# A change to a kernel

A Trainium2 kernel in raw Bass. Each change is traced through the code before it is run; then its result is given, and at the end why.

## The inputs

From the reference program:

~~~python
D_MODEL = 1024
BATCH = 1
SEQ = 128
DEPTH = 2
DEC_BATCH = 1
DEC_SEQ = 256
PAST_LEN = 128
GRID_W = 64
N_MOD = 6
EPS = 1e-6
POOL_WIDTH = 256
POOL_GROUPS = 4
POOL_GROUP_CH = POOL_WIDTH // POOL_GROUPS
POOL_WINDOWS = (2, 4, 8, 16)
SSD_WIDTH = 256
SSD_HEAD_DIM = 64
SSD_HEADS = SSD_WIDTH // SSD_HEAD_DIM
SSD_GROUPS = 2
SSD_STATE = 128
SSD_CONV = 5
SSD_CHUNK = 128
SSD_CONV_CH = SSD_WIDTH + 2 * SSD_GROUPS * SSD_STATE
ATT_HEADS = 4
ATT_HEAD_DIM = 64
ATT_QK = 2 * ATT_HEAD_DIM
ATT_V = 2 * ATT_HEAD_DIM
ATT_WIDTH = ATT_HEADS * ATT_V
Q_BLOCK = 128
ROPE_THETA = 10000.0
MIX_WIDTH = POOL_WIDTH + SSD_WIDTH + ATT_WIDTH
IN_COLS = POOL_WIDTH + SSD_WIDTH + SSD_CONV_CH + 2 * SSD_HEADS + 2 * ATT_HEADS * ATT_QK + ATT_HEADS * ATT_V
PEER_HEADS = 8
PEER_KEYS = 128
PEER_EXPERTS = PEER_KEYS * PEER_KEYS
PEER_TOPK = 16
PEER_QDIM = 256
PEER_HALF = PEER_QDIM // 2
PEER_BLOCK = 128
kernel_name = "hybrid_pool_ssd_diffattn_peer_dit_step"
~~~

The reference program's inputs, by name, type and shape:

~~~text
x_prompt: float32 [1, 128, 1024]
x_sample: float32 [1, 256, 1024]
cache_attn_k: float32 [1, 2, 128, 4, 128]
cache_attn_v: float32 [1, 2, 128, 4, 128]
state_ssd_fwd: float32 [1, 2, 4, 64, 128]
state_ssd_bwd: float32 [1, 2, 4, 64, 128]
c: float32 [1, 1024]
c_ctx: float32 [1024]
mod_w: float32 [2, 1024, 6144]
mod_b: float32 [2, 6144]
norm1_w: float32 [2, 1024]
norm2_w: float32 [2, 1024]
w_in: float32 [2, 1024, 2824]
pool_w: float32 [2, 4, 64, 64]
pool_scale: float32 [2, 256]
ssd_conv_w: float32 [2, 768, 5]
ssd_conv_b: float32 [2, 768]
ssd_A_log: float32 [2, 2, 4]
ssd_dt_bias: float32 [2, 2, 4]
ssd_D: float32 [2, 2, 4]
ssd_norm_w: float32 [2, 256]
attn_lambda: float32 [2, 4, 64]
attn_subln_w: float32 [2, 128]
w_out: float32 [2, 1024, 1024]
peer_wq: float32 [2, 1024, 2048]
peer_keys: float32 [2, 2, 8, 128, 128]
peer_u: float32 [2, 16384, 1024]
peer_v: float32 [2, 16384, 1024]
final_norm_w: float32 [1024]
~~~

## The kernel

This version passes the check below. Parts that the changes do not touch are left out, as marked.

~~~python
from contextlib import ExitStack
import numpy as np
import concourse.bass as bass
from concourse import mybir
ALU = mybir.AluOpType
ACT = mybir.ActivationFunctionType
F32 = mybir.dt.float32
U32 = mybir.dt.uint32
AX_X = mybir.AxisListType.X
P = 128
D = 1024
DB = D // P
DEPTH = 2
EPS = 1e-6
POOL_WINDOWS = (2, 4, 8, 16)
GRID_W = 64
SSD_HEADS = 4
CONV_BLOCKS = 6
TAPS = 5
ATT_HEADS = 4
ATT_SCALE = 64 ** -0.5
PEER_HEADS = 8
TOPK = 16
EXPERTS = 128 * 128
PICKS = PEER_HEADS * TOPK
CHUNK = 512
BANKS = 4
RING = 10
UNIT = 4
LOT = 64
SHARE = 16
QUAD = 32
LAG = 19
GAP = 3
CELLS = ((0, 1, 16), (1, 1, 8), (2, 2, 5), (4, 4, 3), (8, 8, 1))
PACKED = sum(rows * columns for _, rows, columns in CELLS)
NEG = -1e30
RANK = 1024.0
LOWEST = -3.0e38
STEPS = 2 * DEPTH
W_SLOTS = 2
W_PLACES = 3
MOD_ORDER = (2, 3, 0, 1, 4, 5, 8, 9, 6, 7, 10, 11)
MOD_SCALES = (2, 3, 8, 9)
MOD_FIRST, MOD_LAST = (2, 4, 10), (1, 7, 11)
MOD_AT = {"summed": (4,), "states": (5,), "scanned": (8,), ("head", 0): (9,), ("head", 1): (6,), ("head", 2): (7,),
          "late": (10, 11)}
def rows_at(j):
    before = [] if j in MOD_FIRST else [MOD_ORDER[MOD_ORDER.index(j) - 1]]
    return before + ([j] if j in MOD_LAST else [])
W_IN = {"pz": (0, 512), "xb0": (512, 512), "xb1": (1024, 264), "q": (1288, 512), "k": (1800, 512), "v": (2312, 512)}
def shape_constants():
    j, i = np.arange(P)[:, None], np.arange(P)[None, :]
    parts = {
# ... lines 55 to 58 left out
        "iota": np.tile(RANK * np.arange(TOPK, dtype=np.float32), (P, 1)),
# ... lines 60 to 72 left out
    parts["lam"] = np.tile(np.array([lam_init + [1.0 - x for x in lam_init]]), (P, 1))
# ... lines 74 to 88 left out
    def __init__(self, sems, known):
        self.sems, self.known, self.reached, self.total = sems, known, {}, {}
    def mark(self, name, *key, n=1):
        self.total[name] = self.total.get(name, 0) + n
        self.reached[name, *key] = self.total[name]
        return self.sems[name], n
    def after(self, name, *key):
        if not self.known:
            return self.sems[name], 1
        return self.sems[name], self.known[name, *key]
EVENTS = """indexed consts_in x_in cond_in cond_ready par_in par_ready bias_in
# ... lines 100 to 103 left out
def build_pass(nc, io, where, known):
    jobs, events = known or ({}, {})
    stack = ExitStack()
    with stack:
        def sb(name, cols, dt=F32, rows=P):
            return stack.enter_context(nc.sbuf_tensor(name, [rows, cols], dt))
        sems = {n: stack.enter_context(nc.semaphore(n)) for n in EVENTS}
        for n in range(BANKS):
            sems["psum_full", n] = stack.enter_context(nc.semaphore(f"psum_full{n}"))
            sems["psum_taken", n] = stack.enter_context(nc.semaphore(f"psum_taken{n}"))
        w_landed = [stack.enter_context(nc.semaphore(f"w_landed{n}")) for n in range(W_PLACES)]
        row_landed = [stack.enter_context(nc.semaphore(f"row_landed{n}")) for n in range(RING + W_SLOTS * DB * CHUNK // D + 33)]
        u_used = stack.enter_context(nc.semaphore("u_used"))
        v_used = stack.enter_context(nc.semaphore("v_used"))
        M = Marks(sems, events)
        mark, after = M.mark, M.after
# ... lines 120 to 129 left out
        mod_rows = sb("mod_rows", CHUNK)
# ... lines 131 to 140 left out
        psum = [stack.enter_context(nc.psum_tensor(f"psum{n}", [P, CHUNK], F32)) for n in range(BANKS)]
        acc = [stack.enter_context(nc.psum_tensor(f"acc{n}", [P, CHUNK], F32)) for n in range(2)]
        h_kept = stack.enter_context(nc.psum_tensor("h_kept", [P, D], F32))
        def c(name, a=0, n=None):
            at, size = where[name]
            return const[:, at + a:at + (size if n is None else a + n)]
# ... lines 147 to 149 left out
        def region(at, n):
            return work[:, at:at + n]
        class Layout:
            pass
        def blocks_of(at, b, n):
            return region(at, b * n).rearrange("p (b n) -> p b n", b=b)
        def latent_layout():
            L = Layout()
# ... lines 158 to 191 left out
        def context_layout(early):
            L = Layout()
# ... lines 194 to 247 left out
        def of_layer(layer):
            return slice(QUAD * layer, QUAD * layer + 24)
        def dots_at(k, t):
            return (sum(st.T for st in steps[:k]) + t) % 2 * PICKS
        vw_places = [held[:, :] for held in vw] + [region(16384 + i * CHUNK, CHUNK) for i in range(2)]
        def vw_of(k, t, q):
            return vw_places[q % (4 if k == STEPS - 1 else 2)]
        def job(pe, *key):
            n = len(numbers)
            numbers[key] = n
            if n >= BANKS:
                pe.wait_ge(sems["psum_taken", n % BANKS], n // BANKS)
            return psum[n % BANKS]
        def number(key):
            return jobs.get(key, 0)
        def bank(*key):
            return psum[number(key) % BANKS]
        def made(*key):
            n = numbers.get(key, number(key))
            return sems["psum_full", n % BANKS], 1
        def full(*key):
            return sems["psum_full", number(key) % BANKS], number(key) // BANKS + 1
        def take(*key):
            took.append(key)
            return sems["psum_taken", number(key) % BANKS], 1
        def taken(*key):
            return sems["psum_taken", number(key) % BANKS], number(key) // BANKS + 1
        class Step:
            def __init__(self, k):
                self.k, self.layer, self.s = k, k // 2, 1 - k % 2
                self.first = k % 2 == 0
                self.lat = self.s == 0
                self.T = 2 - self.s
                self.X = 2 * self.s
                self.N = P * self.T
                self.NK = self.N + (P if self.lat else 0)
                self.early = k == 1
                self.L = layouts[k]
        steps = [Step(k) for k in range(STEPS)]
        chunks = []
        for st in steps:
            k, last = st.k, st.T - 1
            if st.first:
                chunks += [(("mod", st.layer, j), ("mod", st.layer, j)) for j in MOD_ORDER[:4]]
            if not st.early:
                chunks += [(("q", k), ("q", k, last)), (("k", k), ("k", k, last))]
            chunks += [(("v", k), ("v", k, last)),
                       (("xb1", k), ("xb", k, 5)), (("xb0", k), ("xb", k, 3)), (("pz", k), ("pz", k, last))]
            if st.first:
                chunks += [(("mod", st.layer, j), ("mod", st.layer, j)) for j in MOD_ORDER[4:10]]
            chunks += [(("wo", k, cc), ("wo", k, last, cc)) for cc in range(2)]
            chunks += [(("wq", k, cc), ("pq", k, 4 * cc + 3)) for cc in range(4)]
            if k + 1 < STEPS and steps[k + 1].early:
                chunks += [((name, k + 1), (name, k + 1, steps[k + 1].T - 1)) for name in "qk"]
            if st.first:
                chunks += [(("mod", st.layer, j), ("mod", st.layer, j)) for j in MOD_ORDER[10:]]
        chunk_no = {key: n for n, (key, _) in enumerate(chunks)}
        w_places = [held[:, :] for held in wring] + [region(10288, DB * CHUNK)]
# ... lines 306 to 313 left out
        def chunk_line(*key):
            return w_places[w_place[chunk_no[key]]][:, 0:DB * W_IN.get(key[0], (0, CHUNK))[1]]
        def chunk(*key):
            return chunk_line(*key).rearrange("p (b n) -> p b n", b=DB)
        def chunk_landed(*key):
            n = chunk_no[key]
            return w_landed[w_place[n]], 16 * w_filled[n]
        plans = gather_plans(steps)
        stream, after_step = [], {}
        for k, plan in enumerate(plans):
            for name, events in plan.items():
                if name is None:
                    after_step[k] = len(stream)
                stream += [(kind, ek, t, r) for kind, ek, t, i in events if kind in "uv"
                           for r in range(i * UNIT, (i + 1) * UNIT)]
        first_v = next(key for key in stream if key[0] == "v")
        row_no = {key: n for n, key in enumerate(stream)}
        slots = [held[:, :] for held in rows]
        extra = []
        def spare(views, first, last):
            extra.append((range(len(slots), len(slots) + len(views)), first, last))
            slots.extend(views)
        beside_context = [region(10288 + i * D, D) for i in range(7)]
        spare(beside_context, after_step[STEPS - 3], row_no["u", STEPS - 2, 0, 0])
        left_free = [region(i * D, D) for i in range(10)]
        spare(left_free, after_step[STEPS - 2], row_no["u", STEPS - 2, 0, 0])
        spare([wring[i][:, j * D:(j + 1) * D] for i in range(W_SLOTS) for j in range(DB * CHUNK // D)],
              row_no["u", STEPS - 1, 0, 0], len(stream))
        spare([region(i * D, D) for i in range(16)], after_step[STEPS - 1], len(stream))
        slot_of, held_before, filled, last_in = [], {}, {}, {}
        for n in range(len(stream)):
            free = list(range(RING)) + [i for which, first, last in extra if first <= n < last for i in which]
            slot = min(free, key=lambda i: last_in.get(i, -1))
            slot_of.append(slot)
            held_before[n] = last_in.get(slot)
            last_in[slot] = n
            filled[n] = filled.get(held_before[n], 0) + 1
        left_by = {after_step[STEPS - 3]: ("picked", STEPS - 3, 1),
                   after_step[STEPS - 2]: ("picked", STEPS - 2, 0),
                   after_step[STEPS - 1]: ("picked", STEPS - 1, 1)}
        counts = {"u": 0, "v": 0}
        used_after = {}
        for key in stream:
            counts[key[0]] += 1
            used_after[key] = counts[key[0]]
        def row(*key):
            n = row_no[key]
            return slots[slot_of[n]], row_landed[slot_of[n]], 16 * filled[n]
        block = stack.enter_context(nc.Block())
        @block.sync
        def _(sp):
            def load(dst, src, name, *key):
                sp.dma_start(dst, src).then_inc(*mark(name, *key, n=16))
            def load_chunk(*key):
                n = chunk_no[key]
                if w_before[n] is not None:
                    sp.wait_ge(*full(*chunks[w_before[n]][1]))
                kind = key[0]
                if kind == "mod":
                    src, at, width = io["mod_w"][key[1]], key[2] * CHUNK, CHUNK
                elif kind in ("wo", "wq"):
                    src, at, width = io["w_out" if kind == "wo" else "peer_wq"][key[1] // 2], key[2] * CHUNK, CHUNK
                else:
                    src, (at, width) = io["w_in"][key[1] // 2], W_IN[kind]
                sp.dma_start(chunk_line(*key), src[:, DB * at:DB * (at + width)]).then_inc(w_landed[w_place[n]], 16)
            def load_params(layer):
                if layer:
                    last = steps[2 * layer - 1]
                    sp.wait_ge(*taken("pm", last.k, 1))
                    sp.wait_ge(*taken("oT", last.k, last.T - 1))
                load(par[:, 0:456], io["params"][layer], "par_in", layer)
            def modulation(layer, order):
                for j in order:
                    load_chunk("mod", layer, j)
# ... lines 388 to 395 left out
            for st in steps:
# ... lines 397 to 431 left out
                else:
                    sp.wait_ge(*taken("v", k, 0))
                    sp.dma_start(io["new_v"][0, layer].rearrange("n h d -> n (h d)"), st.L.v_nat[0])\
                      .then_inc(*mark("newv", layer, n=16))
                    modulation(layer, MOD_ORDER[4:10])
                load_chunk("wo", k, 0)
# ... lines 438 to 456 left out
            for st in steps[-2:]:
# ... lines 458 to 463 left out
                for t in range(st.T):
                    sp.wait_ge(*after("y_ready", st.k, t))
                    dst = io["y_sample"][0, t * P:(t + 1) * P, :] if st.lat else io["y_prompt"][0]
                    sp.dma_start(dst, x[st.X + t][:, :]).then_inc(*mark("y_out", st.k, t, n=16))
            sp.wait_ge(*after("y_out", STEPS - 1, steps[-1].T - 1))
            sp.wait_ge(*after("newk", DEPTH - 1))
            sp.wait_ge(*after("newv", DEPTH - 1))
            sp.wait_ge(*after("states_out", DEPTH - 1))
        @block.gpsimd
        def _(pool):
            for n, (kind, k, t, r) in enumerate(stream):
                col = (steps[k].X + t) * PICKS
                if kind == "u" and r == 0:
                    pool.wait_ge(*after("indexed", k, t))
                if kind == "v" and r == 0:
                    pool.wait_ge(*after("picked", k, t))
                if n in left_by:
                    pool.wait_ge(*after(*left_by[n]))
                if held_before[n] is not None:
                    before = stream[held_before[n]]
                    pool.wait_ge(u_used if before[0] == "u" else v_used, used_after[before])
                table, at = (io["peer_u"], idx) if kind == "u" else (io["peer_v"], vidx)
                nc.gpsimd.indirect_dma_start(
                    slots[slot_of[n]], None, table,
                    bass.IndirectOffsetOnAxis(ap=at[:, col + r:col + r + 1], axis=0))\
                    .then_inc(row_landed[slot_of[n]], 16)
        @block.tensor
        def _(pe):
            mm, tr = nc.tensor.matmul, nc.tensor.transpose
            def modulation(layer, order):
                if layer == 0 and order[0] == MOD_ORDER[0]:
                    pe.wait_ge(*after("consts_in"))
                    pe.wait_ge(*after("cond_ready"))
                for j in order:
                    p = job(pe, "mod", layer, j)
                    pe.wait_ge(*chunk_landed("mod", layer, j))
                    w = chunk("mod", layer, j)
                    for b in range(DB):
                        g = b % 4 * QUAD
                        ins = mm(p[g:g + QUAD, :], cond3[:, b, :], w[:, b, :], start=(b < 4), stop=(b >= 4))
                    ins.then_inc(*made("mod", layer, j))
                    for done in rows_at(j):
                        add_groups(layer, done)
                    yield ("mod", j)
            def add_groups(layer, j):
                p = job(pe, "modr", layer, j)
                pe.wait_ge(*taken("mod", layer, j))
                mm(p[of_layer(layer), :], c("rows_of", 22 - 2 * j, 24), mod_part, start=True, stop=True)\
                    .then_inc(*made("modr", layer, j))
            def widen(st, vec, name):
                for half in range(2):
                    p = job(pe, name, st.k, vec, half)
                    at = QUAD * st.layer + 2 * (2 * vec + half) + st.s
                    mm(p[:, :], ident[of_layer(st.layer), at:at + 1].broadcast_to([24, P]), mod_rows[of_layer(st.layer), :],
                       start=True, stop=True).then_inc(*made(name, st.k, vec, half))
            def widen_first(st):
                pe.wait_ge(*after("mod_whole", st.layer, 0))
                widen(st, 1, "mod_a")
                widen(st, 0, "mod_b")
            def widen_second(st):
                pe.wait_ge(*after("mod_whole", st.layer, 1))
                widen(st, 2, "mod_g1")
                widen(st, 4, "mod_a")
                widen(st, 3, "mod_b")
            def modulate_at(st, point):
                if st.first:
                    for _ in modulation(st.layer, MOD_AT[point]):
                        pass
            def turn_h(st, which, only=None):
                name = ("hT1", "hT2")[which]
                for t in range(st.T) if only is None else (only,):
                    pe.wait_ge(*after(("h1", "h2")[which], st.k, t))
                    for half in range(2):
                        p = job(pe, name, st.k, t, half)
                        for i in range(4):
                            b = 4 * half + i
                            ins = tr(p[:, i * P:(i + 1) * P], hn[st.X + t][:, b * P:(b + 1) * P], ident)
                        ins.then_inc(*made(name, st.k, t, half))
            def project(st, name, n, slot=0, key=None):
                k = st.k
                key = key or (name, k)
                pe.wait_ge(*chunk_landed(*key))
                w = chunk(*key)
                for t in range(st.T):
                    jk = (name, k, t)
                    p = job(pe, *jk)
                    for b in range(DB):
                        ins = mm(p[:, 0:n], st.L.hT[0][:, b, t * P:(t + 1) * P], w[:, b, slot:slot + n],
                                 start=(b == 0), stop=(b == DB - 1))
                    ins.then_inc(*made(*jk))
            def conv_project(st, blocks, key):
                pe.wait_ge(*chunk_landed(*key))
                w = chunk(*key)
                for i, bb in enumerate(blocks):
                    p = job(pe, "xb", st.k, bb)
                    for b in range(DB):
                        ins = mm(p[:, 0:st.N], w[:, b, i * P:(i + 1) * P], st.L.hT[0][:, b, 0:st.N],
                                 start=(b == 0), stop=(b == DB - 1))
                    ins.then_inc(*made("xb", st.k, bb))
            def opening(st):
                k, T = st.k, st.T
                yield "start"
                widen_first(st)
                yield "h"
                turn_h(st, 0)
                pe.wait_ge(*taken("hT1", k, T - 1, 1))
                project(st, "q", CHUNK)
                yield ("in", 0)
                project(st, "k", CHUNK)
                yield ("in", 1)
            def dense(st):
                k, T, N = st.k, st.T, st.N
                project(st, "v", CHUNK)
                yield ("in", 2)
                yield "rope"
                project(st, "dt", 8, slot=256, key=("xb1", k))
                conv_project(st, range(4, 6), ("xb1", k))
                yield ("in", 3)
                conv_project(st, range(4), ("xb0", k))
                yield ("in", 4)
                yield "dt"
                project(st, "pz", CHUNK)
                yield ("in", 5)
                p = job(pe, "cum", k)
# ... lines 588 to 685 left out
                def scores_of(t, h):
                    for m in range(2):
                        p = job(pe, "s", k, t, h, m)
                        mm(p[:, 0:st.NK], st.L.qT[64 * m:64 * m + 64, h, t * P:(t + 1) * P], st.L.kT[64 * m:64 * m + 64, h, 0:st.NK],
                           start=True, stop=True).then_inc(*made("s", k, t, h, m))
# ... lines 691 to 759 left out
                modulate_at(st, "late")
            def gather(kind, k, t, i):
                if kind == "s" and t == 0 and i == PICKS // SHARE - 1:
                    pe.wait_ge(*taken("modr", steps[k].layer, MOD_ORDER[-1]))
                    widen(steps[k], 5, "mod_g2")
                if kind != "v":
                    return
                if i == 0 and ("v", k, t, 0) != first_v:
                    pe.wait_ge(*after("acc_free", *previous_tile(steps, k, t)))
                r = i * UNIT
# ... lines 770 to 773 left out
                for _, landed, count in four:
                    pe.wait_ge(landed, count)
                for half in range(2):
                    for j in range(4):
                        at = (r + j) % SHARE * QUAD
                        ins = mm(acc[half][QUAD * j:QUAD * (j + 1), :], w[:, at:at + QUAD],
                                 four[j][0][:, half * CHUNK:(half + 1) * CHUNK], start=(r == 0), stop=(r + 4 == PICKS))
                        if half:
                            ins.then_inc(v_used, 1)
            run_beside(steps, plans, lambda layer: modulation(layer, MOD_ORDER[:4]), opening, dense, gather)
        @block.scalar
        def _(act):
            A = nc.scalar.activation
            def take_rows(layer, j):
                n = MOD_ORDER.index(j)
                if n or layer:
                    act.wait_ge(*full("modr", *((layer, MOD_ORDER[n - 1]) if n else (layer - 1, MOD_ORDER[-1]))))
                if layer and not n:
                    act.wait_ge(*after("picked", 2 * layer - 1, steps[2 * layer - 1].T - 1))
                act.wait_ge(*full("mod", layer, j))
                A(mod_part, bank("mod", layer, j)[:, :], ACT.Copy).then_inc(*take("mod", layer, j))
            def widen(st, vec, name, dst):
                for half in range(2):
                    act.wait_ge(*full(name, st.k, vec, half))
                    ins = A(dst[:, half * CHUNK:(half + 1) * CHUNK], bank(name, st.k, vec, half)[:, :], ACT.Copy)
                    ins.then_inc(*take(name, st.k, vec, half))
            def widen_first(st):
                if st.k:
                    act.wait_ge(*after("h2", st.k - 1, steps[st.k - 1].T - 1))
                widen(st, 1, "mod_a", mod_a)
                widen(st, 0, "mod_b", mod_b)
            def widen_second(st):
                if st.k:
                    act.wait_ge(*after("x_mid", st.k - 1, steps[st.k - 1].T - 1))
                widen(st, 2, "mod_g1", mod_g1)
                act.wait_ge(*after("h1", st.k, st.T - 1))
                widen(st, 4, "mod_a", mod_a)
                widen(st, 3, "mod_b", mod_b)
            def modulation(layer):
                for j in MOD_ORDER[:4]:
                    take_rows(layer, j)
                    yield ("mod", j)
            def modulate_at(st, point):
                if st.first:
                    for j in MOD_AT[point]:
                        take_rows(st.layer, j)
            def carry(dst, src, *key, scale=1.0):
                act.wait_ge(*full(*key))
                A(dst, src, ACT.Copy, scale=scale).then_inc(*take(*key))
            def square(st, which, only=None):
                for t in range(st.T) if only is None else (only,):
                    if which == 0:
                        if st.k == 0:
                            act.wait_ge(*after("x_in", 2))
                        elif st.k == 1:
                            act.wait_ge(*after("x_in", 1))
                        else:
                            act.wait_ge(*after("x_new", st.k - 2, t))
                    else:
                        act.wait_ge(*after("x_mid", st.k, t))
                    A(hn[st.X + t][:, :], x[st.X + t][:, :], ACT.Square, accum_out=ss[:, t:t + 1])\
                        .then_inc(*mark("ss", st.k, which, t))
            def turn_h(st, which, only=None):
                name = ("hT1", "hT2")[which]
                for t in range(st.T) if only is None else (only,):
                    for half in range(2):
                        carry(st.L.hT[which][:, 4 * half:4 * half + 4, t * P:(t + 1) * P],
                              bank(name, st.k, t, half)[:, :].rearrange("p (b n) -> p b n", b=4), name, st.k, t, half)
            def opening(st):
                k, T = st.k, st.T
                square(st, 0)
                yield "start"
                widen_first(st)
                yield "h"
                turn_h(st, 0)
                if k and st.lat:
                    act.wait_ge(*after("newv", st.layer))
                for name, where_to in (("q", 0), ("k", 512)):
                    for t in range(T):
                        carry(st.L.qk[t][:, where_to:where_to + 512], bank(name, k, t)[:, :], name, k, t)
                    yield ("in", where_to // 512)
            def dense(st):
                k, T, N = st.k, st.T, st.N
                for t in range(T):
                    carry(st.L.v_nat[t], bank("v", k, t)[:, :], "v", k, t)
                yield ("in", 2)
                yield "rope"
                for t in range(T):
                    carry(dtraw[:, 8 * t:8 * t + 8], bank("dt", k, t)[:, 0:8], "dt", k, t)
                for b in (4, 5):
                    carry(st.L.xraw[:, b, 2:2 + N], bank("xb", k, b)[:, 0:N], "xb", k, b)
                yield ("in", 3)
                for b in range(4):
                    carry(st.L.xraw[:, b, 2:2 + N], bank("xb", k, b)[:, 0:N], "xb", k, b)
                yield ("in", 4)
                if st.first:
# ... lines 870 to 926 left out
                def exps(i):
                    t, h = heads[i]
                    act.wait_ge(*after("mx", k, t, h))
                    for m in range(2):
                        A(st.L.prob[i % 2][m][:, 0:st.NK], bank("s", k, t, h, m)[:, 0:st.NK], ACT.Exp,
                          bias=mx[i % 2][:, m:m + 1], scale=ATT_SCALE,
                          accum_out=sums[i % 2][:, m:m + 1]).then_inc(*take("s", k, t, h, m))
# ... lines 934 to 954 left out
                if not st.lat:
                    act.wait_ge(*after("newv", st.layer))
                turn_h(st, 1)
                for b in range(16):
# ... lines 959 to 972 left out
                modulate_at(st, "late")
            def gather(kind, k, t, i):
                if kind == "s" and t == 0 and i == PICKS // SHARE - 1:
                    if k:
                        act.wait_ge(*after("x_new", k - 1, steps[k - 1].T - 1))
                    widen(steps[k], 5, "mod_g2", mod_g2)
                if kind != "g":
                    return
                at = dots_at(k, t) + i * LOT
                act.wait_ge(*after("act_done", k, t, i))
                A(dots[:, at:at + LOT], dots[:, at:at + LOT], ACT.Gelu_apprx_tanh).then_inc(*mark("gelu", k, t, i))
            act.wait_ge(*after("cond_in"))
            A(cond[:, :], cond[:, :], ACT.Silu).then_inc(*mark("cond_ready"))
            run_beside(steps, plans, modulation, opening, dense, gather)
        @block.vector
        def _(dve):
            V = nc.vector
            done = [0]
            def d(ins):
                done[0] += 1
                ins.then_inc(sems["v_step"], 1)
            def settle():
                dve.wait_ge(sems["v_step"], done[0])
# ... lines 996 to 1018 left out
            def take_rows(layer, j):
                lane = of_layer(layer)
                for done in rows_at(j):
                    if layer == 0 and done == MOD_ORDER[0]:
                        dve.wait_ge(*after("bias_in"))
                    dve.wait_ge(*full("modr", layer, done))
                    V.tensor_tensor(mod_rows[lane, :], mod_rows[lane, :], bank("modr", layer, done)[lane, :], ALU.add)\
                        .then_inc(*take("modr", layer, done))
                    dve.wait_ge(*taken("modr", layer, done))
                    for n in range(2):
                        if done == MOD_LAST[n]:
# ... lines 1030 to 1032 left out
                            dve.wait_ge(*after("mod_whole", layer, n))
            def modulation(layer):
                for j in MOD_ORDER[:4]:
                    take_rows(layer, j)
                    yield ("mod", j)
            def modulate_at(st, point):
                if st.first:
                    for j in MOD_AT[point]:
                        take_rows(st.layer, j)
            def modulate(st, which, only=None):
                name = ("h1", "h2")[which]
                for t in range(st.T) if only is None else (only,):
                    dve.wait_ge(*after("ss", st.k, which, t))
                    inverse_rms(rstd[:, t:t + 1], ss[:, t:t + 1], D)
                    h = hn[st.X + t][:, :]
                    dve.wait_ge(*taken("mod_a", st.k, 4 if which else 1, 1))
                    d(V.scalar_tensor_tensor(h, x[st.X + t][:, :], rstd[:, t:t + 1], mod_a[:, :], ALU.mult, ALU.mult))
                    settle()
                    dve.wait_ge(*taken("mod_b", st.k, 3 if which else 0, 1))
                    V.tensor_tensor(h, h, mod_b[:, :], ALU.add).then_inc(*mark(name, st.k, t))
# ... lines 1053 to 1067 left out
            def regroup(make, to, at, n):
                for j in range(4):
                    for m in range(4):
                        make(to[QUAD * m:QUAD * (m + 1), at + j:at + n:4], j, m)
            def choose(st, t):
# ... lines 1073 to 1137 left out
                dve.wait_ge(*after("indexed", k, t))
                regroup(lambda out, j, m: d(V.tensor_copy(out, idx[QUAD * j:QUAD * (j + 1), at + m:at + PICKS:4])),
                        vidx, at, PICKS)
                bv = st.L.best_v.rearrange("p (h k) -> p h k", h=PEER_HEADS)
# ... lines 1142 to 1147 left out
                d(V.tensor_reduce(e_sum, bv, AX_X, ALU.add))
                settle()
                d(V.reciprocal(e_sum, e_sum))
                settle()
                V.tensor_tensor(gates[:, at:at + PICKS].rearrange("p (h k) -> p h k", h=PEER_HEADS), bv,
                                e_sum.unsqueeze(2).broadcast_to([P, PEER_HEADS, TOPK]), ALU.mult)\
                    .then_inc(*mark("picked", k, t))
                dve.wait_ge(*after("picked", k, t))
                yield ("exp", t)
            def opening(st):
                yield "start"
                modulate(st, 0)
                yield "h"
                yield ("in", 0)
                yield ("in", 1)
            def dense(st):
                k, T, N = st.k, st.T, st.N
                yield ("in", 2)
                if st.lat:
                    for t in range(T):
                        dve.wait_ge(*taken("q", k, t))
                        dve.wait_ge(*taken("k", k, t))
                        q4 = st.L.qk[t].rearrange("p (u x s i) -> p u x s i", u=16, x=2, s=2)
                        r4 = st.L.rope_tmp.rearrange("p (u x s i) -> p u x s i", u=16, x=2, s=2)
                        sin = c("sin", 64 * t, 64).rearrange("p (x s i) -> p x s i", x=2, s=2)
# ... lines 1173 to 1175 left out
                        settle()
                        q3 = st.L.qk[t].rearrange("p (u i) -> p u i", u=16)
                        d(V.tensor_tensor(q3, q3, c("cos", 64 * t, 64).unsqueeze(1).broadcast_to([P, 16, 64]), ALU.mult))
                        settle()
                        V.tensor_tensor(st.L.qk[t], st.L.qk[t], st.L.rope_tmp, ALU.add).then_inc(*mark("rope", k, t))
                        dve.wait_ge(*after("rope", k, t))
                yield "rope"
# ... lines 1183 to 1276 left out
                    V.tensor_tensor(st.L.enter1, st.L.enter1, bank("st", k)[:, :], ALU.add).then_inc(*take("st", k))
# ... lines 1278 to 1331 left out
                def row_max(i):
                    t, h = heads[i]
                    for m in range(2):
                        dve.wait_ge(*full("s", k, t, h, m))
                        d(V.reduce_max(mx[i % 2][:, m:m + 1], bank("s", k, t, h, m)[:, 0:st.NK], AX_X))
                    settle()
                    V.tensor_scalar(mx[i % 2], mx[i % 2], -ATT_SCALE, None, ALU.mult).then_inc(*mark("mx", k, t, h))
# ... lines 1339 to 1390 left out
            def share(k, t, q):
# ... lines 1392 to 1399 left out
                V.tensor_tensor(vw_of(k, t, q).rearrange("p (g t) -> p g t", t=QUAD),
                                c("quad").unsqueeze(1).broadcast_to(wide),
                                wv[:, q * SHARE:(q + 1) * SHARE].unsqueeze(2).broadcast_to(wide), ALU.mult)\
                    .then_inc(*mark("vw", k, t, q))
            def gather(kind, k, t, i):
                st = steps[k]
                n = st.X + t
# ... lines 1407 to 1452 left out
                        d(V.tensor_tensor(ss[:, 3:4], ss[:, 2:3], ss[:, 3:4], ALU.add))
                        settle()
                        inverse_rms(rstd[:, 3:4], ss[:, 3:4], D)
                        dve.wait_ge(*after("fw_in", k))
                        V.scalar_tensor_tensor(x[n][:, :], x[n][:, :], rstd[:, 3:4], (mod_a if st.lat else hn[st.X])[:, :],
                                               ALU.mult, ALU.mult).then_inc(*mark("y_ready", k, t))
                        dve.wait_ge(*after("y_ready", k, t))
                    dve.sem_inc(*mark("acc_free", k, t))
            dve.wait_ge(*after("consts_in"))
            run_beside(steps, plans, modulation, opening, dense, gather)
    assert sorted(map(str, took)) == sorted(map(str, numbers)), "each psum job is taken once"
    return numbers, M.reached
def previous_tile(steps, k, t):
    if t:
        return k, t - 1
    return k - 1, steps[k - 1].T - 1
def pauses_of(st):
    T = st.T
    names = []
    if st.first and st.k:
        names += [(("mod", j), 8) for j in MOD_ORDER[:4]]
    if not st.early:
        names += [("start", 0), ("h", 5 * T)]
        names += [(("in", i), w * T) for i, w in enumerate((10, 7))]
    names += [(("in", 2), 7 * T), ("rope", 0)]
    names += [(("in", i), w * T) for i, w in ((3, 4.5), (4, 7))]
    names += [("dt", 4), (("in", 5), 7 * T), ("conv", 7), ("xw", 9)]
    for t in range(T):
        names += [(("decay", t), 3), (("seg", t), 14)]
    names += [("y", 3)]
    names += [(("head", i), 6) for i in range(T * ATT_HEADS)]
    names += [("wo", 9)]
    names += [(("mid", t), 14 if t == 0 else 10) for t in range(T)]
    names += [(("wq", i), (10 if i == 0 else 7) * T) for i in range(4)]
    for t in range(T):
        names += [(("ps", t), 6)]
        names += [(("choose", t, i), w) for i, w in enumerate((15, 10, 9, 5, 8, 3, 5, 10))]
        names += [(("exp", t), 2)]
    return names
BESIDE_LATENT = {
# ... lines 1493 to 1502 left out
BESIDE_OPENING = {"h": "u0 u1", ("in", 0): "u2 u3 u4", ("in", 1): "u5", ("in", 2): "u6 u7", ("in", 3): "u8 u9", ("in", 4): "u10"}
def beside_latent(st, early):
    texts = dict(BESIDE_LATENT) if early else BESIDE_LATENT | BESIDE_OPENING | {"dt": "u11"}
    return {name: [(word[0], st.k, 0, int(word[1:])) for word in text.split()] for name, text in texts.items()}
def events_two(st):
    per, lots = PICKS // UNIT, LOT // UNIT
    at = {}
    def put(slot, rank, *event):
        at.setdefault(slot, []).append((rank, event))
    for t in range(st.T):
        first = t * per
        behind = first + LAG + t * GAP
# ... lines 1515 to 1524 left out
ROOM = 0.8
EARLY = 8
def spread(plan, names, events):
    whole, so_far, done = sum(w for _, w in names), 0.0, 0
    for name, weight in names:
        so_far += weight
        upto = int(len(events) * so_far / whole + 1e-6)
        plan.setdefault(name, [])
        plan[name] = plan[name] + events[done:upto]
        done = max(done, upto)
def gather_plans(steps):
    plans, left = [], []
    for k in range(len(steps) + 1):
# ... lines 1538 to 1540 left out
        def part(first, last):
            return names[labels.index(first):labels.index(last) + 1]
        if k and k < len(steps) and steps[k].T == 2:
# ... lines 1544 to 1547 left out
            left = left[EARLY:]
        elif k and k < len(steps):
            most = int(len(left) * ROOM)
            spread(plan, names, left[:most])
            plan[None] = left[most:]
            left = []
        elif k:
            plan[None] = left
        else:
            left = []
        plan.setdefault(None, [])
        plans.append(plan)
    return plans
BEFORE = {("wq", 1): ("start",), ("wq", 2): ("h",), ("ps", 0): (("in", 0), ("in", 1))}
def run_beside(steps, plans, modulation, opening, dense, gather):
    def work(st):
        following = steps[st.k + 1] if st.k + 1 < len(steps) else None
        ahead = opening(following) if following and following.early else None
        if st.first:
            for name in modulation(st.layer):
                if st.k:
                    yield name
        if not st.early:
            yield from opening(st)
        for name in dense(st):
            yield name
            for expected in BEFORE.get(name, ()) if ahead else ():
                assert next(ahead) == expected
        if ahead:
            assert next(ahead, None) is None
    for k, plan in enumerate(plans):
        def beside(name):
            for event in plan.get(name, []):
                gather(*event)
        if k < len(steps):
            seen = []
            for name in work(steps[k]):
                seen.append(name)
                beside(name)
            assert seen == [n for n, _ in pauses_of(steps[k])], seen
        beside(None)
PLAIN = ["x_prompt", "x_sample", "cache_attn_v", "peer_u", "peer_v", "final_norm_w"]
def by_chunks(w, widths):
    at, parts = 0, []
    for width in widths:
        part = w[:, :, at:at + width].reshape(DEPTH, DB, P, width)
        parts.append(part.transpose(0, 2, 1, 3).reshape(DEPTH, P, DB * width))
        at += width
    return np.concatenate(parts, 2)
def laid_out(inputs):
# ... lines 1598 to 1603 left out
    for layer in range(DEPTH):
# ... lines 1605 to 1619 left out
    def columns(at, a, n):
        params[:, :, at:at + n] = a.reshape(DEPTH, n, P).transpose(0, 2, 1)
    def same(at, a, n):
        params[:, :, at:at + n] = a.reshape(DEPTH, 1, n)
# ... lines 1624 to 1635 left out
OUTPUTS = {"y_prompt": (1, 128, 1024), "y_sample": (1, 256, 1024), "new_k": (1, DEPTH, 128, 4, 128),
           "new_v": (1, DEPTH, 128, 4, 128), "new_f": (1, DEPTH, 4, 64, 128), "new_b": (1, DEPTH, 4, 64, 128)}
def declare(nc, arrays):
    io = {name: nc.dram_tensor(name + "_in", a.shape, F32, kind="ExternalInput").ap() for name, a in arrays.items()}
    for name, shape in OUTPUTS.items():
        io[name] = nc.dram_tensor(name + "_out", shape, F32, kind="ExternalOutput").ap()
    for name in ("peer_u", "peer_v"):
        io[name] = io[name].rearrange("l e d -> (l e) d")
    return io
def kernel(**inputs):
    import concourse.bacc as bacc
    from concourse.bass_utils import run_bass_kernel_spmd
    where, const, band_lat, band_ctx = shape_constants()
    arrays = laid_out({name: np.asarray(a) for name, a in inputs.items()})
    arrays |= {"const": const, "band_lat": band_lat, "band_ctx": band_ctx}
    known = None
    for _ in range(2):
        nc = bacc.Bacc("TRN2", target_bir_lowering=False, num_devices=1)
        known = build_pass(nc, declare(nc, arrays), where, known)
    r = run_bass_kernel_spmd(nc, [{name + "_in": a for name, a in arrays.items()}], core_ids=[0]).results[0]
    return tuple(r[name + "_out"] for name in OUTPUTS)
~~~

## The check

Each version is built for the chip and then run in the instruction-level simulator with its race detector on. The run must end, and the outputs must be finite and agree with the reference within bounds. A version can fail by a data race, a semaphore race, a deadlock, NaN or inf, wrong values, a read of memory that it has not written, or a refusal by the build. The simulator fills memory that was never written with NaN and refuses most reads of bytes that still belong to an earlier tile.

## Change 1, to the kernel above

~~~diff
--- before.py
+++ after.py
@@ -282,6 +282,7 @@
                 self.N = P * self.T
                 self.NK = self.N + (P if self.lat else 0)
                 self.early = k == 1
+                self.ahead = k == 3
                 self.L = layouts[k]
         steps = [Step(k) for k in range(STEPS)]
         chunks = []
@@ -334,8 +335,9 @@
             extra.append((range(len(slots), len(slots) + len(views)), first, last))
             slots.extend(views)
         beside_context = [region(10288 + i * D, D) for i in range(7)]
-        spare(beside_context, after_step[STEPS - 3], row_no["u", STEPS - 2, 0, 0])
-        left_free = [region(i * D, D) for i in range(10)]
+        spare(beside_context[:3], after_step[STEPS - 3], after_step[STEPS - 2])
+        spare(beside_context[3:], after_step[STEPS - 3], row_no["u", STEPS - 2, 0, 0])
+        left_free = [region(i * D, D) for i in range(2, 10)]
         spare(left_free, after_step[STEPS - 2], row_no["u", STEPS - 2, 0, 0])
         spare([wring[i][:, j * D:(j + 1) * D] for i in range(W_SLOTS) for j in range(DB * CHUNK // D)],
               row_no["u", STEPS - 1, 0, 0], len(stream))
@@ -539,12 +541,12 @@
                             b = 4 * half + i
                             ins = tr(p[:, i * P:(i + 1) * P], hn[st.X + t][:, b * P:(b + 1) * P], ident)
                         ins.then_inc(*made(name, st.k, t, half))
-            def project(st, name, n, slot=0, key=None):
+            def project(st, name, n, slot=0, key=None, only=None):
                 k = st.k
                 key = key or (name, k)
                 pe.wait_ge(*chunk_landed(*key))
                 w = chunk(*key)
-                for t in range(st.T):
+                for t in range(st.T) if only is None else (only,):
                     jk = (name, k, t)
                     p = job(pe, *jk)
                     for b in range(DB):
@@ -560,16 +562,24 @@
                         ins = mm(p[:, 0:st.N], w[:, b, i * P:(i + 1) * P], st.L.hT[0][:, b, 0:st.N],
                                  start=(b == 0), stop=(b == DB - 1))
                     ins.then_inc(*made("xb", st.k, bb))
+            def tile_ahead(st):
+                widen_first(st)
+                turn_h(st, 0, 0)
+                pe.wait_ge(*taken("hT1", st.k, 0, 1))
+                project(st, "q", CHUNK, only=0)
+                project(st, "k", CHUNK, only=0)
             def opening(st):
                 k, T = st.k, st.T
+                behind = 1 if st.ahead else None
                 yield "start"
-                widen_first(st)
+                if not st.ahead:
+                    widen_first(st)
                 yield "h"
-                turn_h(st, 0)
+                turn_h(st, 0, behind)
                 pe.wait_ge(*taken("hT1", k, T - 1, 1))
-                project(st, "q", CHUNK)
+                project(st, "q", CHUNK, only=behind)
                 yield ("in", 0)
-                project(st, "k", CHUNK)
+                project(st, "k", CHUNK, only=behind)
                 yield ("in", 1)
             def dense(st):
                 k, T, N = st.k, st.T, st.N
@@ -780,7 +790,7 @@
                                  four[j][0][:, half * CHUNK:(half + 1) * CHUNK], start=(r == 0), stop=(r + 4 == PICKS))
                         if half:
                             ins.then_inc(v_used, 1)
-            run_beside(steps, plans, lambda layer: modulation(layer, MOD_ORDER[:4]), opening, dense, gather)
+            run_beside(steps, plans, lambda layer: modulation(layer, MOD_ORDER[:4]), opening, tile_ahead, dense, gather)
         @block.scalar
         def _(act):
             A = nc.scalar.activation
@@ -839,17 +849,25 @@
                     for half in range(2):
                         carry(st.L.hT[which][:, 4 * half:4 * half + 4, t * P:(t + 1) * P],
                               bank(name, st.k, t, half)[:, :].rearrange("p (b n) -> p b n", b=4), name, st.k, t, half)
+            def tile_ahead(st):
+                square(st, 0, 0)
+                widen_first(st)
+                turn_h(st, 0, 0)
+                act.wait_ge(*after("newv", st.layer))
+                for name, where_to in (("q", 0), ("k", 512)):
+                    carry(st.L.qk[0][:, where_to:where_to + 512], bank(name, st.k, 0)[:, :], name, st.k, 0)
             def opening(st):
                 k, T = st.k, st.T
-                square(st, 0)
+                square(st, 0, 1 if st.ahead else None)
                 yield "start"
-                widen_first(st)
+                if not st.ahead:
+                    widen_first(st)
                 yield "h"
-                turn_h(st, 0)
+                turn_h(st, 0, 1 if st.ahead else None)
                 if k and st.lat:
                     act.wait_ge(*after("newv", st.layer))
                 for name, where_to in (("q", 0), ("k", 512)):
-                    for t in range(T):
+                    for t in (1,) if st.ahead else range(T):
                         carry(st.L.qk[t][:, where_to:where_to + 512], bank(name, k, t)[:, :], name, k, t)
                     yield ("in", where_to // 512)
             def dense(st):
@@ -983,7 +1001,7 @@
                 A(dots[:, at:at + LOT], dots[:, at:at + LOT], ACT.Gelu_apprx_tanh).then_inc(*mark("gelu", k, t, i))
             act.wait_ge(*after("cond_in"))
             A(cond[:, :], cond[:, :], ACT.Silu).then_inc(*mark("cond_ready"))
-            run_beside(steps, plans, modulation, opening, dense, gather)
+            run_beside(steps, plans, modulation, opening, tile_ahead, dense, gather)
         @block.vector
         def _(dve):
             V = nc.vector
@@ -1154,9 +1172,11 @@
                     .then_inc(*mark("picked", k, t))
                 dve.wait_ge(*after("picked", k, t))
                 yield ("exp", t)
+            def tile_ahead(st):
+                modulate(st, 0, 0)
             def opening(st):
                 yield "start"
-                modulate(st, 0)
+                modulate(st, 0, 1 if st.ahead else None)
                 yield "h"
                 yield ("in", 0)
                 yield ("in", 1)
@@ -1459,7 +1479,7 @@
                         dve.wait_ge(*after("y_ready", k, t))
                     dve.sem_inc(*mark("acc_free", k, t))
             dve.wait_ge(*after("consts_in"))
-            run_beside(steps, plans, modulation, opening, dense, gather)
+            run_beside(steps, plans, modulation, opening, tile_ahead, dense, gather)
     assert sorted(map(str, took)) == sorted(map(str, numbers)), "each psum job is taken once"
     return numbers, M.reached
 def previous_tile(steps, k, t):
@@ -1559,7 +1579,7 @@
         plans.append(plan)
     return plans
 BEFORE = {("wq", 1): ("start",), ("wq", 2): ("h",), ("ps", 0): (("in", 0), ("in", 1))}
-def run_beside(steps, plans, modulation, opening, dense, gather):
+def run_beside(steps, plans, modulation, opening, tile_ahead, dense, gather):
     def work(st):
         following = steps[st.k + 1] if st.k + 1 < len(steps) else None
         ahead = opening(following) if following and following.early else None
@@ -1585,6 +1605,8 @@
                 seen.append(name)
                 beside(name)
             assert seen == [n for n, _ in pauses_of(steps[k])], seen
+        if k + 1 < len(steps) and steps[k + 1].ahead:
+            tile_ahead(steps[k + 1])
         beside(None)
 PLAIN = ["x_prompt", "x_sample", "cache_attn_v", "peer_u", "peer_v", "final_norm_w"]
 def by_chunks(w, widths):
~~~

### Trace

1. The diff, hunk by hunk.
- `Step` gains `self.ahead`, true for k = 3 only (s = 0, latent, T = 2, X = 0, layer 1).
- The spares: `beside_context[:3]` (columns 10288 to 13360) close at `after_step[2]`. The other four keep their end. `left_free` drops columns 0 to 2048.
- PE: `project` gets `only`. A new `tile_ahead` does `widen_first`, `turn_h`, and q and k for tile 0. `opening` of step 3 keeps tile 1 only.
- ScalarE: the same split, touching `ss`, `hn[0]`, `mod_a`, `mod_b`, `hT[0]` and `qk[0]`.
- VectorE: `modulate(st, 0, 0)` goes ahead, and tile 1 stays in `opening`.
- `run_beside` calls `tile_ahead(steps[3])` after the work of step 2 and before `beside(None)`.

2. Are slots and semaphores still enough? Slots before: 10 + 7 + 10 + 8 + 16 = 51, and `row_landed` has 10 + 8 + 33 = 51. Slots now: 10 + 3 + 4 + 8 + 8 + 16 = 49. No index runs out.

3. Do gathered rows still sit where ScalarE now writes `hT[0]` and `qk[0]`? The layouts are left out, so the exact columns are not known. The freed columns are 0:2048 and 10288:13360. Rows with n below `after_step[2]` belong to events played before `tile_ahead`. PE row reads precede its hT1 transposes, and VectorE row reads precede `h1(3,0)`. ScalarE writes only after `full("hT1", 3, 0, half)`. Rows from `after_step[2]` on never use the freed columns. As far as the printed lines go, the split is coherent.

4. Can ScalarE stall for ever in `square(st, 0, 0)`? It waits for `x_new(1, 0)`. The event order is partly left out. `most = int(len(left) * 0.8)` goes beside step 2. With 32 u and 32 v events per tile and v behind u by `LAG` 19, tile 0 ends near slot 51 of about 87, or about two thirds of the events. That lies inside the 80 percent, so no stall shows.

5. Do jobs and takes keep one order? PE makes mod_a 0, mod_a 1, mod_b 0, mod_b 1, hT1 0, hT1 1, q, k. ScalarE takes exactly these in that order. VectorE supplies `h1(3,0)` after `taken("mod_b", 3, 0, 1)`, which needs nothing from later in its stream. There is no cycle. The SP lines that load chunks ("q", 3) and ("k", 3) are partly left out, so their waits are not judged. The last use of either chunk is still tile 1, as `chunks` says.

6. Does ScalarE overwrite `ss[:, 0:1]`, `mod_a` or `mod_b` too soon? Step 2 read them for h2. `widen_first` waits for `after("h2", 2, 0)`, and earlier ScalarE hT2 carries were behind `h2` too, which covers `ss`. `hn[0]` was used by step 1 tile 0, finished at `x_new(1,0)`. Step 2 uses `hn[2]` and step 1 tile 1 uses `hn[1]`. These are ordered.

7. Who last writes what PE's moved `widen_first` reads? It reads `mod_rows[of_layer(st.layer), :]`, partitions 32:56, all 512 columns, as the moving operand. The writer is VectorE's `take_rows`: `V.tensor_tensor(mod_rows[lane, :], mod_rows[lane, :], bank("modr", layer, done)[lane, :], ALU.add)`. It writes the whole lane on every call, not just the two new rows. The question is whether the last such writes for layer 1 are finished before `tile_ahead` on PE.

8. Layer 1's last groups are `MOD_AT["late"] = (10, 11)`. On PE, `modulate_at(st, "late")` is the last statement of `dense`, just above `def gather`. It therefore runs when the generator is exhausted, after the final pause ("exp", 0) and that pause's events. The next PE code used to be `beside(None)` and is now `tile_ahead`.
By hand, `rows_at(10)` is empty because 10 is in `MOD_FIRST`. `rows_at(11)` is [10, 11]. PE's tail is therefore job m: mod 10, m+1: mod 11, m+2: modr 10, m+3: modr 11. The new code adds m+4: mod_a half 0, m+5: mod_a half 1, m+6: mod_b half 0, m+7: mod_b half 1.

9. Which waits precede mod_a half 0?
- `pe.wait_ge(*after("mod_whole", st.layer, 0))`: marked when `done == MOD_LAST[0]`, that is j = 1, the fourth group. This was met long before the late groups.
- `job` for m+4: `psum_taken[(m+4) % 4]` at (m+4)//4, which is the taking of job m, mod 10, by ScalarE.
- Before modr 11, `pe.wait_ge(*taken("mod", layer, j))` is mod 11, again ScalarE's `A(mod_part, ...)`.
None of these is VectorE's taking of modr 10 or modr 11.

10. Could VectorE have done those additions anyway? It waits for `full("modr", 1, 11)`, raised when PE's own matmul m+3 completes. The very next PE matmul is m+4. VectorE then reads and writes `mod_rows[32:56, :]` while PE streams the same bytes. Nothing runs from that addition to m+4. Taking modr 10 gates only m+6, and taking modr 11 only m+7, by bank rotation. So mod_a half 0 is unordered with both additions, and mod_a half 1 is too, since its rotation wait is mod 11. The Trainium skill's architecture page says that engines run in parallel and are ordered only by semaphores, so issue order gives no cover.

11. Does disjoint content save it? `rows_of` puts nonzero sums in only two rows per group, so the rows needed for vec 0 and 1 get zero added and the value may well survive. The bytes are still written while being read, and the access covers all 24 partitions. An overlap test does not close on equal values.

12. What ordered this before the change? `beside(None)` stood between late and the opening, and most of its remaining v events multiply by `vw`, made in `share` on VectorE after its late additions. The waits inside PE's gather are partly left out. The mod_g2 widening names the dependence explicitly with `pe.wait_ge(*taken("modr", steps[k].layer, MOD_ORDER[-1]))`. `tile_ahead` has no such wait. Step 1's early opening is different: its `widen_first` falls before step 0's late groups, and step 0's `widen_second` had already waited on `mod_whole(0, 1)`.

13. Weighing: the row slots, chunk lifetimes, bank order and marks hold as far as printed. The one fault is the read of `mod_rows` by the moved `widen_first` of step 3, against VectorE's late additions, with no semaphore path from them to mod_a's matmuls on any schedule. No hang or refusal stands before it. The forecast is a data race in SBUF on `mod_rows`, reported at the end of step 2.

Verdict before the run: it fails with a data race (chance of passing: 8 in 100).

### Result

The version failed with a data race.

~~~text
RaceCondition: Single-core race (core 0)
READ(mod_rows) without proper synchronization with prior op WRITE(mod_rows) which is DVE instruction #2163, but this READ is only synchronized with DVE instructions through #2162.
Prior Instruction I-15335 : DVE TensorTensor wait:S[psum_full2]>=82 out=[dt.float32@mod_rows_set+16384:[[512, 24], [1, 512]]] in=[dt.float32@mod_rows_set+16384:[[512, 24], [1, 512]], dt.float32@psum2_set+16384:[[512, 24], [1, 512]]] op=AluOpType.add  update:S[psum_taken2]++1
Current Instruction I-9222 :  PE Matmult wait:S[psum_taken0]>=82 out=[dt.float32@psum0_set:[[512, 128], [1, 512]]] in=[dt.float32@mod_rows_set+16384:[[512, 24], [1, 512]], dt.float32@const_set+36004:[[1124, 24], [0, 128]]] start_tensor_calc=True stop_tensor_calc=True tile_size=(32, 128) tile_position=(32, 0)  update:S[psum_full0]++1
~~~

## Trying a fix

Step 10 found this. The PE read waits `psum_taken0>=82`, so it is job 328, `mod_a` half 0; the DVE write waits `psum_full2>=82`, so it is job 326, `modr` 10. Job 327, `modr` 11, is equally unordered. PE's `tile_ahead` lacks a wait for its taking.

~~~diff
--- before.py
+++ after.py
@@ -564,4 +564,5 @@
                     ins.then_inc(*made("xb", st.k, bb))
             def tile_ahead(st):
+                pe.wait_ge(*taken("modr", st.layer, MOD_ORDER[-1]))
                 widen_first(st)
                 turn_h(st, 0, 0)
~~~

Job 327's taking is `psum_taken3>=82`. VectorE takes job 326 earlier and waits for it, so the new wait covers both additions before either `mod_a` half is read. The next increment of that semaphore is for job 331, which PE issues behind the wait. VectorE's additions need nothing from `tile_ahead`, so no cycle appears. The risk left is a second fault in the left-out layouts, chunk loads or scratch uses; passing is likelier than not. Chance of passing: 77 in 100.

The patched version passed the check.

The run confirms that the one wait closes the race and that no second fault shows in the simulator; the patched version was not run on a chip. The wait cures the fault and keeps the whole change. It gives up only the overlap of `mod_a` half 0 and half 1 with VectorE's last additions, and of `mod_b` half 0, which already waited for the taking of `modr` 10, with the addition of `modr` 11.

## Why change 1 failed

The deciding rule is in the Trainium skill's architecture page: engines run in parallel and are ordered only by semaphores. In the passing kernel, `widen_first` stood after `beside(None)`, whose v events likely waited on VectorE's later `vw` marks; those PE lines are left out. The chip has the same unordered access. Whether values would change is not known, since `rows_of` is left out.

The trace in hindsight. One sentence of step 3 is false by the printed code: rows from `after_step[2]` on do use the freed columns again, because the last `spare` gives `region(i * D, D) for i in range(16)` from `after_step[STEPS - 1]`. The sentence holds only up to `after_step[3]`, and the verdict did not rest on it. Steps 8 to 10 decided it. The pass of the patched version settles the doubts about slots, chunk loads and a stall in steps 2 to 6 for the simulator only. Step 3 rested on left-out layouts, step 4 on partly unseen event lists, step 11 on the unseen `rows_of`, and step 12 partly on unseen waits in `gather` and `dense`.

To carry over. When a reader is moved ahead of a block of other work, check that every write to the range it reads is still ordered before it or after it, directly or through other waits, and on the side that its value needs: an earlier "whole" mark does not cover later additions that rewrite all rows.
